# A change to a kernel

A Trainium2 kernel in Tile. Each change is traced through the code before it is run; then its result is given, and at the end why.

## The reference

~~~python
import jax, jax.numpy as jnp
from jax import lax
import numpy as np
D_MODEL = 1024
BATCH = 1
SEQ = 2048
DEPTH = 1
N_META = 16
ATT_HEAD_DIM = 128
ATT_HEADS = D_MODEL // ATT_HEAD_DIM
ATT_WIDTH = ATT_HEADS * ATT_HEAD_DIM
LRU_WIDTH = D_MODEL
LRU_BLOCK_DIM = 64
LRU_BLOCKS = LRU_WIDTH // LRU_BLOCK_DIM
MIX_WIDTH = ATT_WIDTH + LRU_WIDTH
IN_WIDTH = 4 * ATT_WIDTH + 2 * LRU_WIDTH
CONV_WIDTH = 4
LRU_C = 8.0
Q_BLOCK = 128
RMS_EPS = 1e-6
kernel_name = "hymba_stickbreak_rglru_hybrid"
def rmsnorm(x, g):
    xf = x.astype(jnp.float32)
    y = xf * lax.rsqrt(jnp.mean(xf * xf, axis=-1, keepdims=True) + RMS_EPS)
    return (y * g.astype(jnp.float32)).astype(x.dtype)
def stick_breaking_attention(q, k, v):
    B, T, _ = q.shape
    pad = Q_BLOCK - N_META
    Tp = T + pad
    nb = Tp // Q_BLOCK
    scale = 1.0 / np.sqrt(ATT_HEAD_DIM).astype(np.float32)
    def to_heads(t):
        t = jnp.pad(t.astype(jnp.float32), ((0, 0), (pad, 0), (0, 0)))
        return t.reshape(B, Tp, ATT_HEADS, ATT_HEAD_DIM).transpose(0, 2, 1, 3)
    qh, kh, vh = to_heads(q), to_heads(k), to_heads(v)
    q_blocks = qh.reshape(B, ATT_HEADS, nb, Q_BLOCK, ATT_HEAD_DIM).transpose(2, 0, 1, 3, 4)
    kpos = jnp.arange(Tp)
    def one_block(args):
        i, qi = args
        qpos = i * Q_BLOCK + jnp.arange(Q_BLOCK)
        mask = (kpos[None, :] < qpos[:, None]) & (kpos[None, :] >= pad)
        z = jnp.einsum('bhqd,bhkd->bhqk', qi, kh) * scale
        log_beta = jax.nn.log_sigmoid(z)
        log_1m = jnp.where(mask, log_beta - z, 0.0)
        suffix = lax.cumsum(log_1m, axis=3, reverse=True) - log_1m
        w = jnp.where(mask, jnp.exp(log_beta + suffix), 0.0)
        return jnp.einsum('bhqk,bhkd->bhqd', w, vh)
    o = lax.map(one_block, (jnp.arange(nb), q_blocks))
    o = o.transpose(1, 0, 3, 2, 4).reshape(B, Tp, ATT_WIDTH)[:, pad:]
    return o.astype(q.dtype)
def rglru_branch(x, conv_w, conv_b, gate_a_w, gate_a_b, gate_x_w, gate_x_b, lru_lambda):
    B, T, _ = x.shape
    xp = jnp.pad(x, ((0, 0), (CONV_WIDTH - 1, 0), (0, 0)))
    xc = conv_b + sum(xp[:, j:j + T] * conv_w[j] for j in range(CONV_WIDTH))
    xb = xc.reshape(B, T, LRU_BLOCKS, LRU_BLOCK_DIM)
    r = jax.nn.sigmoid(jnp.einsum('btni,nij->btnj', xb, gate_a_w).reshape(B, T, LRU_WIDTH) + gate_a_b)
    i = jax.nn.sigmoid(jnp.einsum('btni,nij->btnj', xb, gate_x_w).reshape(B, T, LRU_WIDTH) + gate_x_b)
    log_a = (LRU_C * r.astype(jnp.float32)) * jax.nn.log_sigmoid(lru_lambda.astype(jnp.float32))
    a = jnp.exp(log_a)
    b = jnp.sqrt(-jnp.expm1(2.0 * log_a)) * (i * xc).astype(jnp.float32)
    def combine(left, right):
        a1, b1 = left
        a2, b2 = right
        return a1 * a2, a2 * b1 + b2
    _, h = lax.associative_scan(combine, (a, b), axis=1)
    return h.astype(x.dtype)
def hybrid_layer(h, pre_g, post_g, w_in, w_out, att_out_g, lru_out_g, conv_w, conv_b,
                 gate_a_w, gate_a_b, gate_x_w, gate_x_b, lru_lambda):
    u = rmsnorm(h, pre_g)
    p = u @ w_in
    A = ATT_WIDTH
    q, k, v, g_att, x_lru, g_lru = jnp.split(p, [A, 2 * A, 3 * A, 4 * A, 4 * A + LRU_WIDTH], axis=-1)
    att = rmsnorm(stick_breaking_attention(q, k, v), att_out_g) * jax.nn.silu(g_att)
    lru = rglru_branch(x_lru, conv_w, conv_b, gate_a_w, gate_a_b, gate_x_w, gate_x_b, lru_lambda)
    lru = rmsnorm(lru, lru_out_g) * jax.nn.silu(g_lru)
    y = jnp.concatenate([att, lru], axis=-1) @ w_out
    return h + rmsnorm(y, post_g)
def setup_inputs(seed: int = 0) -> dict:
    key = jax.random.key(seed)
    ks = jax.random.split(key, 16)
    f32 = jnp.float32
    x = jax.random.normal(ks[0], (BATCH, SEQ, D_MODEL), f32)
    meta_tokens = jax.random.normal(ks[1], (N_META, D_MODEL), f32)
    pre_g = 1.0 + 0.02 * jax.random.normal(ks[2], (DEPTH, D_MODEL), f32)
    post_g = 1.0 + 0.02 * jax.random.normal(ks[3], (DEPTH, D_MODEL), f32)
    w_in = jax.random.normal(ks[4], (DEPTH, D_MODEL, IN_WIDTH), f32) * D_MODEL ** -0.5
    w_out = jax.random.normal(ks[5], (DEPTH, MIX_WIDTH, D_MODEL), f32) * MIX_WIDTH ** -0.5
    att_out_g = 1.0 + 0.02 * jax.random.normal(ks[6], (DEPTH, ATT_WIDTH), f32)
    lru_out_g = 1.0 + 0.02 * jax.random.normal(ks[7], (DEPTH, LRU_WIDTH), f32)
    conv_w = jax.random.normal(ks[8], (DEPTH, CONV_WIDTH, LRU_WIDTH), f32) * CONV_WIDTH ** -0.5
    conv_b = 0.1 * jax.random.normal(ks[9], (DEPTH, LRU_WIDTH), f32)
    gate_a_w = jax.random.normal(ks[10], (DEPTH, LRU_BLOCKS, LRU_BLOCK_DIM, LRU_BLOCK_DIM), f32) * LRU_BLOCK_DIM ** -0.5
    gate_a_b = 0.1 * jax.random.normal(ks[11], (DEPTH, LRU_WIDTH), f32)
    gate_x_w = jax.random.normal(ks[12], (DEPTH, LRU_BLOCKS, LRU_BLOCK_DIM, LRU_BLOCK_DIM), f32) * LRU_BLOCK_DIM ** -0.5
    gate_x_b = 0.1 * jax.random.normal(ks[13], (DEPTH, LRU_WIDTH), f32)
    a_c = jax.random.uniform(ks[14], (DEPTH, LRU_WIDTH), f32, 0.9, 0.999)
    a0 = a_c ** (1.0 / LRU_C)
    lru_lambda = jnp.log(a0) - jnp.log1p(-a0)
    return {"x": x, "meta_tokens": meta_tokens, "pre_g": pre_g, "post_g": post_g,
            "w_in": w_in, "w_out": w_out, "att_out_g": att_out_g, "lru_out_g": lru_out_g,
            "conv_w": conv_w, "conv_b": conv_b, "gate_a_w": gate_a_w, "gate_a_b": gate_a_b,
            "gate_x_w": gate_x_w, "gate_x_b": gate_x_b, "lru_lambda": lru_lambda}
def reference(x, meta_tokens, pre_g, post_g, w_in, w_out, att_out_g, lru_out_g, conv_w, conv_b,
              gate_a_w, gate_a_b, gate_x_w, gate_x_b, lru_lambda):
    B = x.shape[0]
    meta = jnp.broadcast_to(meta_tokens.astype(x.dtype)[None], (B, N_META, D_MODEL))
    h = jnp.concatenate([meta, x], axis=1)
    for l in range(DEPTH):
        h = hybrid_layer(h, pre_g[l], post_g[l], w_in[l], w_out[l], att_out_g[l], lru_out_g[l],
                         conv_w[l], conv_b[l], gate_a_w[l], gate_a_b[l], gate_x_w[l], gate_x_b[l],
                         lru_lambda[l])
    return h[:, N_META:]
_drawn_inputs = setup_inputs
def setup_inputs(seed=0):
    import zlib
    import numpy as np
    out = dict(_drawn_inputs(seed))
    spreads = {}
    factors = {'pre_g': 2.768,
     'post_g': 4.242,
     'att_out_g': 5.473,
     'lru_out_g': 5.939,
     'gate_a_b': 5.026,
     'gate_x_b': 3.06}
    for name, (base, spread) in spreads.items():
        noise = np.random.default_rng([zlib.crc32(name.encode()), seed]).standard_normal(out[name].shape)
        drawn = base * np.exp(spread * noise) if base else spread * noise
        out[name] = __import__('jax').numpy.asarray(drawn.astype(out[name].dtype))
    for name, factor in factors.items():
        out[name] = (out[name] * factor).astype(out[name].dtype)
    return out
~~~

## The kernel

This version passes the check below. Parts that the changes do not touch are left out, as marked.

~~~python
# ... lines 1 to 3 stand in the diff
from concourse import mybir
from concourse.masks import make_identity
F32 = mybir.dt.float32
F32R = mybir.dt.float32r
F16 = mybir.dt.float16
AF = mybir.ActivationFunctionType
ALU = mybir.AluOpType
AX = mybir.AxisListType
PSUM = bass.MemoryType.PSUM
DRAM = bass.MemoryType.DRAM
BF16 = mybir.dt.bfloat16
P = 128
D = 1024
KT = D // P
NM = 16
S = 2048
T = NM + S
H = 8
NQ = S // P
# ... lines 23 to 27 left out
VSC = 2.0 ** -21
WS = 16384.0
NB = 1 + 2 * NQ
CW, CB, GAB, GXB, LAM, LRG, ATG = 0, 32, 40, 48, 56, 64, 72
NPP = 80
# ... lines 33 to 41 left out
def segments(n):
    cols = NM + P * n
    m = -(-cols // 1024)
    base, extra = divmod(n, m)
    sizes = [base] * m
    for j in range(extra):
        sizes[m - 1 - j] += 1
    out, b = [], 0
    for j, s in enumerate(sizes):
        out.append((b, s, j == 0))
        b += s
    return out[::-1]
def hybrid_layer(nc, tc, I, out):
    import contextlib
    act, dve, pool, pe, sp = nc.scalar, nc.vector, nc.gpsimd, nc.tensor, nc.sync
# ... lines 57 to 59 left out
    dram = es.enter_context(tc.tile_pool(name="scratch", bufs=1, space=DRAM))
    al_d = [dram.tile([KT, P, 512], F32, name=f"al_d{g}") for g in range(4)]
    aa_d = [dram.tile([KT, P, 512], F32, name=f"aa_d{g}") for g in range(4)]
    yl_d = dram.tile([S, D], F32, name="yl_d")
    const = es.enter_context(tc.tile_pool(name="const", bufs=1))
    pp = const.tile([P, NPP], F32, name="pp")
# ... lines 66 to 70 left out
    nsp = const.tile([P, KT], F32, name="nsp")
    nsp_m = const.tile([P, KT], F32, name="nsp_m")
    nsp_m2 = const.tile([P, KT], F32, name="nsp_m2")
    rl = const.tile([P, NQ], F32, name="rl")
    ra = const.tile([P, NQ], F32, name="ra")
    acc_l = const.tile([P, S], F32, name="acc_l")
    acc_a = const.tile([P, S], F32, name="acc_a")
    prm = lambda base, j: pp[:, base + j:base + j + 1]
    kp = es.enter_context(tc.tile_pool(name="kqv", bufs=1))
    sg = es.enter_context(tc.tile_pool(name="seg", bufs=2))
    op = es.enter_context(tc.tile_pool(name="o", bufs=2))
    sm = es.enter_context(tc.tile_pool(name="small", bufs=4))
    psz = es.enter_context(tc.tile_pool(name="psz", bufs=2, space=PSUM))
    pso = es.enter_context(tc.tile_pool(name="pso", bufs=1, space=PSUM))
    p1 = contextlib.ExitStack()
    up = p1.enter_context(tc.tile_pool(name="u", bufs=1))
    wp = p1.enter_context(tc.tile_pool(name="w", bufs=2))
    st = p1.enter_context(tc.tile_pool(name="stage", bufs=4))
    p2 = contextlib.ExitStack()
    rp = p2.enter_context(tc.tile_pool(name="rows", bufs=4, side="right"))
    sl = p2.enter_context(tc.tile_pool(name="lstage", bufs=1, side="right"))
    psm = p1.enter_context(tc.tile_pool(name="psm", bufs=2, space=PSUM))
# ... lines 93 to 95 left out
    def frow():
        return sg.tile([P, 1040], F32, name="row", bufs=5)
    def row():
        return rp.tile([P, 1036], F32, name="lrow")
    def stage(tag):
        return (st if tag == "sa" else sl).tile([P, 512], F32, name=tag, bufs=2)
    def load_w(col, home=None, raw=None):
        if raw is None:
            raw = wp.tile([P, KT, P], F32, name="wraw", bufs=1)
        else:
            raw = raw[:, :D].rearrange("p (k c) -> p k c", k=KT)
        if home is None:
            wH = wp.tile([P, KT, P], F16, name="wH", bufs=3)
            wL = wp.tile([P, KT, P], F16, name="wL", bufs=3)
        else:
            wH, wL = (home.bitcast(F16)[:, x * D:(x + 1) * D].rearrange("p (k c) -> p k c", k=KT) for x in range(2))
        sp.dma_start(out=raw, in_=I["w_in"][col])
        m = sm.tile([P, 4], F32, name="wm", bufs=6)
# ... lines 114 to 119 stand in the diff
        dve.tensor_scalar(out=m[:, 1:2], in0=m[:, 1:2], scalar1=1e-30, scalar2=2.0 ** -W_EXP, op0=ALU.max, op1=ALU.mult)
        dve.tensor_scalar(out=m[:, 1:2].bitcast(I32), in0=m[:, 1:2].bitcast(I32), scalar1=0x7F800000, scalar2=None,
                          op0=ALU.bitwise_and)
        dve.reciprocal(out=m[:, 3:4], in_=m[:, 1:2])
# ... lines 124 to 131 stand in the diff
        for kt in range(KT):
            for a, b in ((wH, uH), (wH, uL), (wL, uH)):
# ... lines 134 to 140 stand in the diff
        return t
    def norm_tile(src, rows, t0):
        xt = frow()
        x2 = sg.tile([P, 1024], F32, name="w") if t0 // P % 2 else sg.tile([P, 1024], F32, name="wT", bufs=3)
        sp.dma_start(out=xt[:rows, :D], in_=src)
        ss = sm.tile([P, 1], F32, name="ss")
        act.activation(out=x2[:rows, :D], in_=xt[:rows, :D], func=AF.Square, accum_out=ss[:rows])
        act.activation(out=ss[:rows], in_=ss[:rows], func=AF.Sqrt, bias=eps[:rows], scale=1.0 / D)
        dve.reciprocal(out=ss[:rows], in_=ss[:rows])
        pool.tensor_tensor(out=xt[:rows, :D], in0=xt[:rows, :D], in1=pgt[:rows], op=ALU.mult)
        xh, xl = x2.bitcast(F16)[:, :D], x2.bitcast(F16)[:, D:2 * D]
# ... lines 152 to 154 left out
        if t0 < PE_T:
# ... lines 156 to 159 left out
            act.copy(out=uH[:, :, t0:t0 + rows], in_=z[:, 0, :, :rows])
            dve.tensor_copy(out=uL[:, :, t0:t0 + rows], in_=z[:, 1, :, :rows])
            return
        sp.dma_start_transpose(uH[:, :, t0:t0 + rows], xh[:rows])
        sp.dma_start_transpose(uL[:, :, t0:t0 + rows], xl[:rows])
    KV_CH = [(0, 144), (144, 384), (528, 512), (1040, 512), (1552, 512)]
    kqv = {}
# ... lines 167 to 187 stand in the diff
            kqv["vl"] = sm.tile([P, len(KV_CH)], F32, name="vl", bufs=2)
            kqv["vu"] = unscale(w, 1.0 / VSC)
        v = kqv["v"]
        c0, n = KV_CH[j]
        a = kp.tile([P, 1040], F32, name="va")
        if j == 0:
# ... lines 194 to 200 stand in the diff
        t = stage("sv").bitcast(F16).rearrange("p (x c) -> p x c", x=2)
        act.copy(out=t[:, 0, :n], in_=d)
        dve.tensor_tensor(out=t[:, 1, :n], in0=d, in1=t[:, 0, :n], op=ALU.subtract)
        o = 0
        if j == 0:
            tm = sm.tile([P, P], F16, name="tm", bufs=1)
            pool.memset(tm[:, 3 * NM:], 0.0)
            for x, y in enumerate((0, 0, 1)):
                dve.tensor_copy(out=tm[:, x * NM:(x + 1) * NM], in_=t[:, y, 0:NM])
            sp.dma_start_transpose(v[:, 0:1, :], tm)
            o = NM
        b0, nb = (c0 + o - NM) // P, (n - o) // P
        dve.tensor_scalar(out=kqv["vb"][:, b0:b0 + nb].unsqueeze(2),
                          in0=a[:, 1 + o:1 + n].rearrange("p (b c) -> p b c", c=P)[:, :, P - 1:P],
                          scalar1=kqv["vu"], scalar2=None, op0=ALU.mult)
        for x in range(2):
            sp.dma_start_transpose(v[:, 1 + x * NQ + b0:1 + x * NQ + b0 + nb, :], t[:, x, o:n])
    def z_scale(wq, wk):
# ... lines 219 to 274 stand in the diff
        dve.scalar_tensor_tensor(out=g[:, :n], in0=ps[:, :n], scalar=w, in1=g[:, :n], op0=ALU.mult, op1=ALU.mult)
        return g
    def att_out(h, g, o, vsc):
        cs = slice(g * 512, (g + 1) * 512)
        ot = op.tile([P, 512], F32, name="ot")
        for i in range(4):
            c = slice(i * P, (i + 1) * P)
            act.activation(out=ot[:, c], in_=o[:, c], func=AF.Identity, scale=vsc,
                           bias=kqv["vb"][:, 4 * g + i:4 * g + i + 1])
        sq = op.tile([P, 512], F32, name="sq", bufs=1)
        act.activation(out=sq, in_=ot, func=AF.Square)
        if h == 0:
            pool.tensor_scalar(out=acc_a[:, cs], in0=sq, scalar1=1.0, scalar2=0.0, op0=ALU.mult, op1=ALU.add)
        else:
            pool.tensor_tensor(out=acc_a[:, cs], in0=acc_a[:, cs], in1=sq, op=ALU.add)
# ... lines 290 to 301 stand in the diff
    X_CH = split_chunks(HT, 3)
    def decay():
        lam = pp[:, LAM:LAM + KT]
        y = sm.tile([P, KT], F32, name="y", bufs=1)
        s2 = sm.tile([P, KT], F32, name="s2", bufs=1)
        pol = sm.tile([P, KT], F32, name="pol", bufs=1)
        dve.scalar_tensor_tensor(out=y, in0=lam, scalar=-1.0, in1=lam, op0=ALU.mult, op1=ALU.min)
        act.activation(out=y, in_=y, func=AF.Exp)
        dve.tensor_scalar(out=s2, in0=y, scalar1=2.0, scalar2=None, op0=ALU.add)
# ... lines 311 to 320 left out
        dve.scalar_tensor_tensor(out=nsp, in0=pol, scalar=2.0, in1=y, op0=ALU.mult, op1=ALU.add)
        dve.tensor_scalar(out=nsp, in0=nsp, scalar1=8.0, scalar2=None, op0=ALU.mult)
        dve.tensor_scalar(out=nsp_m, in0=nsp, scalar1=-1.0, scalar2=None, op0=ALU.mult)
        dve.tensor_scalar(out=nsp_m2, in0=nsp, scalar1=-2.0, scalar2=None, op0=ALU.mult)
    def lru_gates_w(c):
        raw = sl.tile([P, 2, P], F32, name="graw", bufs=1)
        gH = sl.tile([P, 2, P], F32R, name="gH", bufs=1)
        gL = sl.tile([P, 2, P], F32R, name="gL", bufs=1)
        sp.dma_start(out=raw, in_=I["gates"][c])
# ... lines 330 to 336 stand in the diff
            if half == 0:
                pool.memset(xs[0][:, 0:3], 0.0)
# ... lines 339 to 400 stand in the diff
                n = min(512 - a, HT - o)
                dve.scalar_tensor_tensor(out=gt[:, a:a + n], in0=hs[half][:, o:o + n], scalar=prm(LRG, c),
                                         in1=gt[:, a:a + n], op0=ALU.mult, op1=ALU.mult)
                a += n
            sp.dma_start(out=al_d[g][c], in_=gt)
    def inv_rms(acc, i0, n, dst, home, pt):
        for g in range(i0, i0 + n, 4):
            b3 = home().bitcast(BF16)
            a = acc[:, g * P:g * P + 512]
            for x in range(3):
                part = b3[:, x * 512:(x + 1) * 512]
                act.copy(out=part, in_=a)
                if x < 2:
                    dve.tensor_tensor(out=a, in0=a, in1=part, op=ALU.subtract)
            for i in range(4):
                for x in range(3):
                    pe.matmul(out=pt[:, g + i:g + i + 1], lhsT=b3[:, x * 512 + i * P:x * 512 + (i + 1) * P], rhs=onesb[:, 0:1],
                              start=(x == 0), stop=(x == 2))
        s = slice(i0, i0 + n)
        act.activation(out=dst[:, s], in_=pt[:, s], func=AF.Sqrt, bias=eps, scale=1.0 / D)
        dve.reciprocal(out=dst[:, s], in_=dst[:, s])
    sp.dma_start(out=pp, in_=I["pp"])
# ... lines 423 to 427 left out
    sp.dma_start(out=pgt, in_=I["pre_g"])
    dve.tensor_reduce(out=gm[:, 0:1], in_=pgt, axis=AX.X, op=ALU.max, apply_absolute_value=True)
    dve.tensor_scalar(out=gm[:, 0:1], in0=gm[:, 0:1], scalar1=1e-15, scalar2=2.0 ** -U_EXP, op0=ALU.max, op1=ALU.mult)
    dve.tensor_scalar(out=ius.bitcast(I32), in0=gm[:, 0:1].bitcast(I32), scalar1=0x7F800000, scalar2=None,
                      op0=ALU.bitwise_and)
    dve.reciprocal(out=gm[:, 3:4], in_=ius)
    pool.tensor_scalar(out=pgt, in0=pgt, scalar1=gm[:, 3:4], scalar2=0.0, op0=ALU.mult, op1=ALU.add)
# ... lines 435 to 449 stand in the diff
    norm_tile(I["meta"], NM, 0)
    done, xdone, xs = 0, 0, []
    for j, (c0, n) in enumerate(KV_CH):
        while NM + P * done < c0 + n:
            norm_tile(I["x"][done * P:(done + 1) * P, :], P, NM + P * done)
            if done < 3:
                prefetch(row() if done == 2 else None, None if done == 2 else row())
            done += 1
        if j == 4:
            gw = lru_gates_w(0)
            hs = lru_mix(0, xs[:1], gw)
        if j == 0:
            wk = take("k0")
        elif j == 1:
            wv, wq, wx = take("v0"), take("q0"), take("xl0")
# ... lines 465 to 476 left out
    def load_wo(half, homes, c0=0, c1=KT):
        ws = []
        for c in range(c0, c1):
            raw = lw["ar"].tile([P, D], F32, name="araw")
            wH, wL = homes(c)
            sp.dma_start(out=raw, in_=I["w_out"][half * D + c * P:half * D + (c + 1) * P, :])
            act.copy(out=wH, in_=raw)
            dve.tensor_tensor(out=wL, in0=raw, in1=wH, op=ALU.subtract)
            ws.append((wH, wL))
        return ws
    lw = {}
    def load_early():
        lw["ar"] = es.enter_context(tc.tile_pool(name="ar", bufs=3, side="right"))
# ... lines 490 to 567 stand in the diff
    psy = es.enter_context(tc.tile_pool(name="psy", bufs=3, space=PSUM))
    def home_wo(c):
        pool = lw["wo"] if c < 2 else wo
        return tuple(pool.tile([P, D], F32R, name=f"wo{x}{c}") for x in "HL")
    def home_att(c):
        if c == 0:
            return tuple(kp.tile([P, D], F32R, name=n) for n in ("kH", "kL"))
        if c == 1:
            return tuple(kp.tile([P, D], F32R, name=n) for n in ("qH", "qL"))
# ... lines 577 to 582 left out
            return tuple(sg.tile([P, D], F32R, name="wT", bufs=3) for _ in range(2))
        return home_wo((8, 9, 0)[c - 5])
    def out_proj(src, tt, ws):
        raw = lw["ar"].tile([P, KT, P], F32, name="araw")
# ... lines 587 to 589 left out
        sp.dma_start(out=raw, in_=src[g][:, :, o * P:(o + 1) * P].rearrange("c p t -> p c t"))
        act.copy(out=aH, in_=raw)
        dve.tensor_tensor(out=aL, in0=raw, in1=aH, op=ALU.subtract)
        for half in range(2):
            ps = psy.tile([P, 512], F32, name="y")
            cs = slice(512 * half, 512 * half + 512)
            k = 0
            for c in range(KT):
                wH, wL = ws[c]
# ... lines 599 to 606 left out
        gt = op.tile([P, 512], F32, name="ot")
        for i in range(12 if g == 2 else 12, 4 * g + 4):
            attend(i, zs, o)
        ot = att_out(H - 1, g, o, vsc)
        att_gate(H - 1, g, None, None, ot, gt)
    for tt in range(NQ):
        for half, cs, ps in out_proj(al_d, tt, ws):
# ... lines 614 to 618 left out
    sp.dma_start(out=pg[:, :D], in_=I["post_g"])
    for tt in range(NQ):
        rs = slice(tt * P, (tt + 1) * P)
# ... lines 622 to 624 left out
        sp.dma_start(out=yl[:, :D], in_=yl_d[rs, :])
        sp.dma_start(out=xt[:, :D], in_=I["x"][rs, :])
        ss = sm.tile([P, 2], F32, name="ss")
        for half, cs, ps in out_proj(aa_d, tt, ws):
# ... lines 629 to 635 left out
        for half in range(2):
# ... lines 637 to 645 left out
    pp = np.concatenate([cw] + [col(f[n][0]) for n in ("conv_b", "gate_a_b", "gate_x_b", "lru_lambda",
                                                       "lru_out_g", "att_out_g")], axis=1)
    ga, gx = (f[n][0].reshape(KT, 2, 64, 64) for n in ("gate_a_w", "gate_x_w"))
    g = np.stack([np.concatenate([ga[:, 0], gx[:, 0]], axis=2), np.concatenate([gx[:, 1], ga[:, 1]], axis=2)], axis=2)
    gates = np.concatenate([g, g], axis=1)
# ... lines 651 to 675 left out
~~~

## The check

Each version is built for the chip and then run in the instruction-level simulator with its race detector on. The run must end, and the outputs must be finite and agree with the reference within bounds. A version can fail by a data race, a semaphore race, a deadlock, NaN or inf, wrong values, a read of memory that it has not written, or a refusal by the build. The simulator fills memory that was never written with NaN and refuses most reads of bytes that still belong to an earlier tile. Tile gives a tile its slot at its first write; tiles of one tag take their slots in the order in which the code first writes them, while other ready work may be reordered; a deadlock over slots is found when the kernel is built.

## Change 1, to the kernel above

~~~diff
--- before.py
+++ after.py
@@ -1,3 +1,4 @@
+import heapq
 import numpy as np
 import concourse.bass as bass
 import concourse.tile as tile
@@ -114,6 +115,7 @@
         dve.tensor_reduce(out=m[:, 0:1], in_=raw, axis=AX.XY, op=ALU.max, apply_absolute_value=True)
         dg = sm.tile([P, P], BF16, name="dg", bufs=1)
         dve.tensor_scalar(out=dg, in0=identb, scalar1=m[:, 0:1], scalar2=None, op0=ALU.mult)
+        yield
         ps = psm.tile([P, 512], F32, name="mm")
         pe.matmul(out=ps[:, :P], lhsT=onesb, rhs=dg, start=True, stop=True)
         dve.tensor_reduce(out=m[:, 1:2], in_=ps[:, :P], axis=AX.X, op=ALU.max)
@@ -124,8 +126,12 @@
         dve.tensor_scalar(out=m[:, 2:3], in0=m[:, 1:2], scalar1=ius, scalar2=None, op0=ALU.mult)
         act.activation(out=wH, in_=raw, func=AF.Copy, scale=m[:, 3:4])
         dve.scalar_tensor_tensor(out=wL, in0=raw, scalar=m[:, 3:4], in1=wH, op0=ALU.mult, op1=ALU.subtract)
-        return wH, wL, m[:, 2:3]
+        yield wH, wL, m[:, 2:3]
     def proj(w, c0, n):
+        for ps in proj_steps(w, c0, n):
+            pass
+        return ps
+    def proj_steps(w, c0, n):
         wH, wL, _ = w
         ps = psm.tile([P, 512], F32, name="mm")
         k = 0
@@ -134,7 +140,7 @@
                 pe.matmul(out=ps[:, :n], lhsT=a[:, kt, :], rhs=b[:, kt, c0:c0 + n],
                           start=(k == 0), stop=(k == 3 * KT - 1))
                 k += 1
-        return ps
+            yield ps
     def unscale(w, f):
         t = sm.tile([P, 1], F32, name="us", bufs=6)
         dve.tensor_scalar(out=t, in0=w[2], scalar1=f, scalar2=None, op0=ALU.mult)
@@ -167,21 +173,21 @@
     def pair(ps, n, hi, lo):
         act.activation(out=hi, in_=ps[:, :n], func=AF.Copy, scale=PSC)
         dve.scalar_tensor_tensor(out=lo, in0=ps[:, :n], scalar=PSC, in1=hi, op0=ALU.mult, op1=ALU.subtract)
-    def k_chunk(h, w, j):
+    def k_chunk(h, w, j, ps=None):
         if j == 0:
             kqv["kH"] = kp.tile([P, T], F16, name="kH")
             kqv["kL"] = kp.tile([P, T], F16, name="kL")
         c0, n = KV_CH[j]
-        pair(proj(w, c0, n), n, kqv["kH"][:, c0:c0 + n], kqv["kL"][:, c0:c0 + n])
-    def q_chunk(h, w, j):
+        pair(ps or proj(w, c0, n), n, kqv["kH"][:, c0:c0 + n], kqv["kL"][:, c0:c0 + n])
+    def q_chunk(h, w, j, ps=None):
         if j == 0:
             kqv["qH"] = kp.tile([P, S], F16, name="qH")
             kqv["qL"] = kp.tile([P, S], F16, name="qL")
         c0, n = KV_CH[j]
         if j == 0:
             c0, n = NM, n - NM
-        pair(proj(w, c0, n), n, kqv["qH"][:, c0 - NM:c0 - NM + n], kqv["qL"][:, c0 - NM:c0 - NM + n])
-    def v_chunk(h, w, j):
+        pair(ps or proj(w, c0, n), n, kqv["qH"][:, c0 - NM:c0 - NM + n], kqv["qL"][:, c0 - NM:c0 - NM + n])
+    def v_chunk(h, w, j, ps=None):
         if j == 0:
             kqv["v"] = kp.tile([P, NB, P], F16, name="v")
             kqv["vb"] = sm.tile([P, NQ], F32, name="vb", bufs=2)
@@ -194,7 +200,7 @@
             pool.memset(a[:, 0:1], 0.0)
         else:
             dve.tensor_copy(out=a[:, 0:1], in_=kqv["vl"][:, j - 1:j])
-        act.activation(out=a[:, 1:n + 1], in_=proj(w, c0, n)[:, :n], func=AF.Copy, scale=VSC)
+        act.activation(out=a[:, 1:n + 1], in_=(ps or proj(w, c0, n))[:, :n], func=AF.Copy, scale=VSC)
         dve.tensor_copy(out=kqv["vl"][:, j:j + 1], in_=a[:, n:n + 1])
         d = a[:, 520:520 + n]
         pool.tensor_tensor(out=d, in0=a[:, 0:n], in1=a[:, 1:n + 1], op=ALU.subtract)
@@ -219,56 +225,68 @@
         t = sm.tile([P, 1], F32, name="zs", bufs=2)
         dve.tensor_scalar(out=t, in0=wq[2], scalar1=wk[2], scalar2=-SCALE / PSC ** 2, op0=ALU.mult, op1=ALU.mult)
         return t
-    def attend(i, zs, o):
-        kH, kL, qH, qL, v = (kqv[n] for n in ("kH", "kL", "qH", "qL", "v"))
-        qs = slice(i * P, i * P + P)
-        ocol = slice((i % 4) * P, (i % 4) * P + P)
-        segs = segments(i + 1)
-        prev = None
-        for si, (b0, nb, meta) in enumerate(segs):
-            s0 = 0 if meta else NM + P * b0
-            m0 = NM if meta else 0
-            L = P * nb + m0
-            parts = 1 if L <= 512 else 2
-            n = L // parts
-            z = psz.tile([P, 2, 512], F32, name="z")
-            for a in range(parts):
-                c = slice(s0 + a * n, s0 + (a + 1) * n)
+    class Seg:
+        def __init__(self, i, si, b0, nb, meta, n):
+            self.i, self.si, self.b0, self.nb, self.meta, self.last = i, si, b0, nb, meta, si == n - 1
+            self.m0 = NM if meta else 0
+            self.s0 = 0 if meta else NM + P * b0
+            self.L = P * nb + self.m0
+        def scores(self):
+            kH, kL, qH, qL = (kqv[n] for n in ("kH", "kL", "qH", "qL"))
+            qs = slice(self.i * P, self.i * P + P)
+            self.parts = 1 if self.L <= 512 else 2
+            n = self.n = self.L // self.parts
+            self.z = z = psz.tile([P, 2, 512], F32, name="z")
+            for a in range(self.parts):
+                c = slice(self.s0 + a * n, self.s0 + (a + 1) * n)
                 for x, (l, r) in enumerate(((qH, kH), (qH, kL), (qL, kH))):
                     pe.matmul(out=z[:, a, :n], lhsT=l[:, qs], rhs=r[:, c], start=(x == 0), stop=(x == 2))
-            om = frow()
-            act.activation(out=om[:, :L].rearrange("p (a c) -> p a c", a=parts), in_=z[:, :parts, :n], func=AF.Sigmoid,
-                           scale=zs)
-            if si == 0:
+        def products(self, zs, prev):
+            L, nb, m0, om = self.L, self.nb, self.m0, frow()
+            act.activation(out=om[:, :L].rearrange("p (a c) -> p a c", a=self.parts), in_=self.z[:, :self.parts, :self.n],
+                           func=AF.Sigmoid, scale=zs)
+            if self.si == 0:
                 pool.affine_select(out=om[:, L - P:L], in_=om[:, L - P:L], pattern=[[-1, P]],
                                    compare_op=ALU.is_gt, fill=1.0, base=0, channel_multiplier=1)
             dve.tensor_tensor_scan(out=om[:, 0:L][:, ::-1], data0=om[:, 0:L][:, ::-1], data1=om[:, 0:L][:, ::-1],
-                                   initial=WS if si == 0 else prev, op0=ALU.mult, op1=ALU.bypass)
-            prev = om[:, 0:1]
-            nt = 2 * nb + (1 if meta else 0)
+                                   initial=WS if self.si == 0 else prev, op0=ALU.mult, op1=ALU.bypass)
+            nt = 2 * nb + (1 if self.meta else 0)
             w = sg.tile([P, 16 * P], F16, name="w", bufs=2)
-            r0 = P if meta else 0
+            r0 = P if self.meta else 0
             hi, lo = w[:, r0:r0 + nb * P], w[:, r0 + nb * P:r0 + 2 * nb * P]
-            if meta:
+            if self.meta:
                 pool.memset(w[:, 3 * NM:P], 0.0)
                 mv = w[:, 0:4 * NM].rearrange("p (x c) -> p x c", c=2 * NM)
                 act.copy(out=mv[:, :, 0:NM], in_=om[:, 0:NM].unsqueeze(1).broadcast_to([P, 2, NM]))
                 dve.tensor_tensor(out=w[:, NM:2 * NM], in0=om[:, 0:NM], in1=w[:, 0:NM], op=ALU.subtract)
             act.copy(out=hi, in_=om[:, m0:L])
             dve.tensor_tensor(out=lo, in0=om[:, m0:L], in1=hi, op=ALU.subtract)
-            wT = sg.tile([P, 16, P], F16, name="wT", bufs=3)
-            sp.dma_start_transpose(wT[:, :nt, :], w[:, :nt * P])
+            self.wT = sg.tile([P, 16, P], F16, name="wT", bufs=3)
+            sp.dma_start_transpose(self.wT[:, :nt, :], w[:, :nt * P])
+            self.t0 = nt - 2 * nb
+            return om[:, 0:1]
+        def output(self, o):
+            v, wT, nb, b0 = kqv["v"], self.wT, self.nb, self.b0
             prods = []
-            if meta:
+            if self.meta:
                 prods.append((v[:, 0, :], wT[:, 0, :]))
-            t0 = nt - 2 * nb
             for b in range(nb):
                 vH, vL = v[:, 1 + b0 + b, :], v[:, 1 + NQ + b0 + b, :]
-                tH, tL = wT[:, t0 + b, :], wT[:, t0 + nb + b, :]
+                tH, tL = wT[:, self.t0 + b, :], wT[:, self.t0 + nb + b, :]
                 prods += [(vH, tH), (vH, tL), (vL, tH)]
+            c = slice((self.i % 4) * P, (self.i % 4) * P + P)
             for x, (l, r) in enumerate(prods):
-                pe.matmul(out=o[:, ocol], lhsT=l, rhs=r, start=(si == 0 and x == 0),
-                          stop=(si == len(segs) - 1 and x == len(prods) - 1))
+                pe.matmul(out=o[:, c], lhsT=l, rhs=r, start=(self.si == 0 and x == 0),
+                          stop=(self.last and x == len(prods) - 1))
+    def tile_segs(i):
+        segs = segments(i + 1)
+        return [Seg(i, si, *t, len(segs)) for si, t in enumerate(segs)]
+    def attend(i, zs, o):
+        prev = None
+        for sg_ in tile_segs(i):
+            sg_.scores()
+            prev = sg_.products(zs, prev)
+            sg_.output(o)
     def silu(ps, n, w, tag):
         g = stage(tag)
         act.activation(out=g[:, :n], in_=ps[:, :n], func=AF.Sigmoid, scale=w)
@@ -290,12 +308,12 @@
         return ot
     def att_gate_early(h, g, w, us):
         sp.dma_start(out=aa_d[g][h], in_=silu(proj(w, NM + 512 * g, 512), 512, us, "sa"))
-    def att_gate(h, g, w, us, ot, gt=None):
+    def att_gate(h, g, w, us, ot, gt=None, ps=None):
         if w is None:
             gt = gt or stage("sa")
             sp.dma_start(out=gt, in_=aa_d[g][h])
         else:
-            gt = silu(proj(w, NM + 512 * g, 512), 512, us, "sa")
+            gt = silu(ps or proj(w, NM + 512 * g, 512), 512, us, "sa")
         dve.scalar_tensor_tensor(out=gt, in0=ot, scalar=prm(ATG, h), in1=gt, op0=ALU.mult, op1=ALU.mult)
         sp.dma_start(out=aa_d[g][h], in_=gt)
     HT = T // 2
@@ -330,7 +348,7 @@
         act.copy(out=gH, in_=raw)
         dve.tensor_tensor(out=gL, in0=raw, in1=gH, op=ALU.subtract)
         return gH, gL
-    def lru_x(c, m, w, us, xs):
+    def lru_x(c, m, w, us, xs, ps=None):
         half, j = divmod(m, 3)
         if j == 0:
             xs.append(row())
@@ -339,62 +357,80 @@
             else:
                 dve.tensor_copy(out=xs[1][:, 0:3], in_=xs[0][:, HT:HT + 3])
         a, n = X_CH[j]
-        ps = proj(w, half * HT + a, n)
+        ps = ps or proj(w, half * HT + a, n)
         act.activation(out=xs[half][:, 3 + a:3 + a + n], in_=ps[:, :n], func=AF.Copy, scale=us)
-    def lru_mix(c, xs, gw, left=None):
-        xcs, rs, ss = [], [], []
-        for xl in xs:
-            xc = row()
+    class Mix:
+        def __init__(self, c, xs, gw, left=None):
+            self.c, self.xs, self.gw, self.left, self.xcs, self.rs, self.cs = c, xs, gw, left, [], [], {}
+        def conv(self, m):
+            c, xl, xc = self.c, self.xs[m], row()
+            self.xcs.append(xc)
             dve.tensor_scalar(out=xc[:, :HT], in0=xl[:, 0:HT], scalar1=prm(CW, 4 * c), scalar2=prm(CB, c),
                               op0=ALU.mult, op1=ALU.add)
             for j in range(1, 4):
                 dve.scalar_tensor_tensor(out=xc[:, :HT], in0=xl[:, j:j + HT], scalar=prm(CW, 4 * c + j),
                                          in1=xc[:, :HT], op0=ALU.mult, op1=ALU.add)
-            R = frow()
-            for a, n in X_CH:
-                gH, gL = gw
-                for blk in range(2):
-                    own, oth = (slice(0, 64), slice(64, P))[::1 - 2 * blk]
-                    cs = sl.tile([P, X_CH[0][1]], F32R, name=f"cs{blk}", bufs=1)
-                    act.copy(out=cs[own, :n], in_=xc[own, a:a + n])
-                    dve.tensor_tensor(out=cs[oth, :n], in0=xc[own, a:a + n], in1=cs[own, :n], op=ALU.subtract)
-                    ps = psm.tile([P, 512], F32, name="gg", bufs=1)
-                    pe.matmul(out=ps[:, :n], lhsT=gH[:, blk, :], rhs=cs[:, :n], start=True, stop=False)
-                    pe.matmul(out=ps[:, :n], lhsT=gL[:, blk, :], rhs=cs[:, :n], start=False, stop=True)
-                    act.activation(out=R[own, a:a + n], in_=ps[own, :n], func=AF.Sigmoid, bias=pp[own, GAB + c:GAB + c + 1])
-                    act.activation(out=xl[own, a:a + n], in_=ps[oth, :n], func=AF.Sigmoid, bias=pp[oth, GXB + c:GXB + c + 1])
-            pool.tensor_tensor(out=xc[:, :HT], in0=xc[:, :HT], in1=xl[:, :HT], op=ALU.mult)
-            xcs.append(xc)
-            rs.append(R)
-        for R in rs:
-            s = frow()
-            act.activation(out=s[:, :HT], in_=R[:, :HT], func=AF.Tanh, scale=nsp[:, c:c + 1])
-            ss.append(s)
-        for xl, R, s in zip(xs, rs, ss):
-            act.activation(out=xl[:, :HT], in_=R[:, :HT], func=AF.Exp, scale=nsp_m[:, c:c + 1])
-            act.activation(out=R[:, :HT], in_=R[:, :HT], func=AF.Exp, scale=nsp_m2[:, c:c + 1])
-            dve.scalar_tensor_tensor(out=s[:, :HT], in0=R[:, :HT], scalar=1.0, in1=s[:, :HT], op0=ALU.add, op1=ALU.mult)
-        for s in ss:
-            act.activation(out=s[:, :HT], in_=s[:, :HT], func=AF.Sqrt)
-        for a_t, xc, s in zip(xs, xcs, ss):
-            half = 0 if left is None else 1
-            pool.tensor_tensor(out=xc[:, :HT], in0=xc[:, :HT], in1=s[:, :HT], op=ALU.mult)
-            init = left[:, HT - 1:HT] if half else 0.0
-            left = xc
-            dve.tensor_tensor_scan(out=xc[:, :HT], data0=a_t[:, :HT], data1=xc[:, :HT], initial=init,
-                                   op0=ALU.mult, op1=ALU.add)
-            act.activation(out=s[:, :HT], in_=xc[:, :HT], func=AF.Square)
-            lo = 0 if half else NM
-            dst = acc_l[:, half * HT + lo - NM:half * HT + HT - NM]
-            if c == 0:
-                pool.tensor_scalar(out=dst, in0=s[:, lo:HT], scalar1=1.0, scalar2=0.0, op0=ALU.mult, op1=ALU.add)
-            else:
-                pool.tensor_tensor(out=dst, in0=dst, in1=s[:, lo:HT], op=ALU.add)
-        return xcs
-    def lru_gate(c, w, us, hs):
-        for g in range(4):
+        def gate_in(self, m, k):
+            (a, n), blk = X_CH[k // 2], k % 2
+            own, oth = (slice(0, 64), slice(64, P))[::1 - 2 * blk]
+            xc = self.xcs[m]
+            self.cs[m, k] = cs = sl.tile([P, X_CH[0][1]], F32R, name=f"cs{blk}", bufs=1)
+            act.copy(out=cs[own, :n], in_=xc[own, a:a + n])
+            dve.tensor_tensor(out=cs[oth, :n], in0=xc[own, a:a + n], in1=cs[own, :n], op=ALU.subtract)
+        def gate_out(self, m, k):
+            (a, n), blk, c = X_CH[k // 2], k % 2, self.c
+            own, oth = (slice(0, 64), slice(64, P))[::1 - 2 * blk]
+            if k == 0:
+                self.rs.append(frow())
+            cs, R, xl = self.cs.pop((m, k)), self.rs[m], self.xs[m]
+            gH, gL = self.gw
+            ps = psm.tile([P, 512], F32, name="gg", bufs=1)
+            pe.matmul(out=ps[:, :n], lhsT=gH[:, blk, :], rhs=cs[:, :n], start=True, stop=False)
+            pe.matmul(out=ps[:, :n], lhsT=gL[:, blk, :], rhs=cs[:, :n], start=False, stop=True)
+            act.activation(out=R[own, a:a + n], in_=ps[own, :n], func=AF.Sigmoid, bias=pp[own, GAB + c:GAB + c + 1])
+            act.activation(out=xl[own, a:a + n], in_=ps[oth, :n], func=AF.Sigmoid, bias=pp[oth, GXB + c:GXB + c + 1])
+            if k == 5:
+                xc = self.xcs[m]
+                pool.tensor_tensor(out=xc[:, :HT], in0=xc[:, :HT], in1=xl[:, :HT], op=ALU.mult)
+        def ends(self):
+            c, ss, left = self.c, [], self.left
+            for R in self.rs:
+                s = frow()
+                act.activation(out=s[:, :HT], in_=R[:, :HT], func=AF.Tanh, scale=nsp[:, c:c + 1])
+                ss.append(s)
+            for xl, R, s in zip(self.xs, self.rs, ss):
+                act.activation(out=xl[:, :HT], in_=R[:, :HT], func=AF.Exp, scale=nsp_m[:, c:c + 1])
+                act.activation(out=R[:, :HT], in_=R[:, :HT], func=AF.Exp, scale=nsp_m2[:, c:c + 1])
+                dve.scalar_tensor_tensor(out=s[:, :HT], in0=R[:, :HT], scalar=1.0, in1=s[:, :HT], op0=ALU.add, op1=ALU.mult)
+            for s in ss:
+                act.activation(out=s[:, :HT], in_=s[:, :HT], func=AF.Sqrt)
+            for a_t, xc, s in zip(self.xs, self.xcs, ss):
+                half = 0 if left is None else 1
+                pool.tensor_tensor(out=xc[:, :HT], in0=xc[:, :HT], in1=s[:, :HT], op=ALU.mult)
+                init = left[:, HT - 1:HT] if half else 0.0
+                left = xc
+                dve.tensor_tensor_scan(out=xc[:, :HT], data0=a_t[:, :HT], data1=xc[:, :HT], initial=init,
+                                       op0=ALU.mult, op1=ALU.add)
+                act.activation(out=s[:, :HT], in_=xc[:, :HT], func=AF.Square)
+                lo = 0 if half else NM
+                dst = acc_l[:, half * HT + lo - NM:half * HT + HT - NM]
+                if c == 0:
+                    pool.tensor_scalar(out=dst, in0=s[:, lo:HT], scalar1=1.0, scalar2=0.0, op0=ALU.mult, op1=ALU.add)
+                else:
+                    pool.tensor_tensor(out=dst, in0=dst, in1=s[:, lo:HT], op=ALU.add)
+            return self.xcs
+    def lru_mix(c, xs, gw, left=None):
+        mix = Mix(c, xs, gw, left)
+        for m in range(len(xs)):
+            mix.conv(m)
+            for k in range(6):
+                mix.gate_in(m, k)
+                mix.gate_out(m, k)
+        return mix.ends()
+    def lru_gate(c, w, us, hs, gs=range(4), ps=None):
+        for g in gs:
             t0 = NM + 512 * g
-            gt = silu(proj(w, t0, 512), 512, us, "sl")
+            gt = silu(ps or proj(w, t0, 512), 512, us, "sl")
             a = 0
             while a < 512:
                 half, o = divmod(t0 + a, HT)
@@ -435,15 +471,31 @@
     ctile = {"q": 0, "k": 8, "v": 16, "ga": 24, "xl": 32, "gl": 40}
     order = ["k0", "v0", "q0", "xl0"]
     for h in range(H):
-        order += [f"gl{h}", f"ga{h}"][::1 if h else -1]
+        order += [f"{x}{h}" for x in ("gl", "ga")]
         if h + 1 < H:
-            order += [f"{x}{h + 1}" for x in ("xl", "k", "v", "q")]
+            order += [f"{x}{h + 1}" for x in ("xl", "k", "q", "v")]
+    order[4:7] = ["xl1", "ga0", "gl0"]
     loaded, cursor = {}, [0]
     def prefetch(home=None, raw=None):
         if cursor[0] < len(order):
             o = order[cursor[0]]
-            loaded[o] = load_w(ctile[o[:-1]] + int(o[-1]), home, raw)
             cursor[0] += 1
+            parts = load_w(ctile[o[:-1]] + int(o[-1]), home, raw)
+            next(parts)
+            loaded[o] = next(parts)
+    def prefetch_steps():
+        if cur.get("loading"):
+            clk.at(1.0, prefetch_steps)
+            return
+        cur["loading"] = True
+        o = order[cursor[0]]
+        cursor[0] += 1
+        parts = load_w(ctile[o[:-1]] + int(o[-1]))
+        next(parts)
+        def rest():
+            loaded[o] = next(parts)
+            cur["loading"] = False
+        clk.at(LAG_W, rest)
     def take(name):
         return loaded.pop(name)
     prefetch()
@@ -490,78 +542,220 @@
         lw["wo"] = es.enter_context(tc.tile_pool(name="woe", bufs=1, side="right"))
         return load_wo(1, lambda c: tuple(lw["wo"].tile([P, D], F32R, name=f"wo{x}{c}") for x in "HL"), 0, 2)
     NJ = len(KV_CH)
-    def lru_first(c):
-        w = take(f"xl{c}")
-        us = unscale(w, 1.0)
-        prefetch()
-        xs = []
-        for m in range(6):
-            lru_x(c, m, w, us, xs)
-        return xs
+    class Clock:
+        def __init__(self):
+            self.t, self.todo, self.n = 0.0, [], 0
+        def at(self, dt, f):
+            heapq.heappush(self.todo, (self.t + dt, self.n, f))
+            self.n += 1
+        def run(self):
+            while self.todo and self.todo[0][0] <= self.t:
+                heapq.heappop(self.todo)[2]()
+        def flush(self):
+            while self.todo:
+                t, _, f = heapq.heappop(self.todo)
+                self.t = max(self.t, t)
+                f()
+    clk = Clock()
+    LAG_W = 14.0
+    def task(w, c0, n, after):
+        for ps in proj_steps(w, c0, n):
+            clk.t += 3 * n / 2400
+            yield
+        after(ps)
+    def call(f):
+        f()
+        return
+        yield
+    def mix_steps(mix, m, lag, gap, then=None):
+        mix.conv(m)
+        mix.gate_in(m, 0)
+        mix.gate_in(m, 1)
+        def out(k):
+            mix.gate_out(m, k)
+            clk.t += 0.3
+            if k + 2 < 6:
+                mix.gate_in(m, k + 2)
+            if k < 5:
+                clk.at(gap, lambda: out(k + 1))
+            elif then:
+                clk.at(gap, then)
+        clk.at(lag, lambda: out(0))
+    def weave(h, zs, vsc, fill, fill_us):
+        segs = [x for i in range(NQ) for x in tile_segs(i)]
+        cost = [3.1 * x.L / 1000 + 1.2 for x in segs]
+        pe_us = sum((3 * x.L + 3 * P * x.nb) / 2400 for x in segs)
+        pace = (fill_us + pe_us) / sum(cost)
+        due, nz, no, prev, o = clk.t, 0, 0, None, None
+        ready = []
+        while no < len(segs):
+            clk.run()
+            if no < nz and segs[no].i < len(vready) and clk.t >= max(ready[no], vready[segs[no].i]):
+                x = segs[no]
+                if x.i % 4 == 0 and x.si == 0:
+                    o = pso.tile([P, 512], F32, name="o")
+                x.output(o)
+                clk.t += 3 * P * x.nb / 2400
+                no += 1
+                if x.i % 4 == 3 and x.last:
+                    ots[h, x.i // 4] = att_out(h, x.i // 4, o, vsc)
+                continue
+            if nz < len(segs) and clk.t >= due and nz - no < 4:
+                x = segs[nz]
+                x.scores()
+                prev = x.products(zs, prev if x.si else None)
+                clk.t += 3 * x.L / 2400
+                ready.append(clk.t + 8.0 + 0.0048 * x.L)
+                due = max(due, clk.t - 6.0) + pace * cost[nz]
+                nz += 1
+                continue
+            if fill and next(fill[0], 0) == 0:
+                fill.pop(0)
+            elif not fill:
+                t = [max(ready[no], vready[segs[no].i])] if no < nz else []
+                if nz < len(segs) and nz - no < 4:
+                    t.append(due)
+                if clk.todo:
+                    t.append(clk.todo[0][0])
+                clk.t = max(clk.t, min(t))
+    ots, nxt, vready = {}, {}, []
+    def head_tasks(h):
+        c = h + 1
+        wv, wg, wl = (lambda: cur["v"]), (lambda: cur["ga"]), (lambda: cur["gl"])
+        def start(x, name):
+            def f():
+                if x == "gl" and h:
+                    assert cur["hs of"] == h
+                cur[x] = take(name)
+                cur["u" + x] = unscale(cur[x], 1.0)
+            return call2(f)
+        def ga(g):
+            return late(lambda: task(cur["ga"], NM + 512 * g, 512,
+                                     lambda ps: gate_when(h, g, ps)))
+        def gl(g):
+            return late(lambda: task(cur["gl"], NM + 512 * g, 512,
+                                     lambda ps: lru_gate(h, None, cur["ugl"], cur["hs"], [g], ps)))
+        def xl(m):
+            half, j = divmod(m, 3)
+            a, n = X_CH[j]
+            return late(lambda: task(cur["xl"], half * HT + a, n,
+                                     lambda ps: lru_x(c, m, None, cur["uxl"], nxt["xs"], ps)))
+        def v(j):
+            def after(ps):
+                v_chunk(h, cur["v"], j, ps)
+                vready[:] += [clk.t + 9.0] * (KV_CH[j][1] // P)
+            return late(lambda: task(cur["v"], *KV_CH[j], after))
+        def conv(m):
+            def f():
+                if m == 0:
+                    nxt["mix"] = Mix(c, nxt["xs"], lru_gates_w(c))
+                    mix_steps(nxt["mix"], 0, 12.0, 4.0)
+            return call2(f)
+        f = []
+        vready.clear()
+        if h:
+            f += [v(j) for j in range(NJ)]
+            f += [call2(prefetch_steps)]
+            f += [start("gl", f"gl{h}"), start("ga", f"ga{h}")]
+            f += [gl(0), gl(1), ga(0), gl(2), gl(3), call2(prefetch_steps), ga(1)]
+            f += [start("xl", f"xl{c}"), xl(0), xl(1), xl(2), ga(2), ga(3), call2(prefetch_steps)]
+            f += [conv(0), xl(3), xl(4), xl(5), call2(prefetch_steps)]
+        else:
+            vready[:] = [0.0] * NQ
+            f += [start("xl", "xl1"), xl(0), xl(1), start("ga", "ga0"), ga(0), xl(2), xl(3), ga(1), xl(4), xl(5),
+                  call2(prefetch_steps), start("gl", "gl0"), gl(0), gl(1), ga(2), ga(3), call2(prefetch_steps),
+                  gl(2), gl(3), call2(prefetch_steps), conv(0)]
+        return f
+    def call2(f):
+        def g():
+            f()
+            return
+            yield
+        return g()
+    def late(f):
+        yield from f()
+    def gate_when(h, g, ps):
+        gt = silu(ps, 512, cur["uga"], "sa")
+        def f():
+            if (h, g) not in ots:
+                clk.at(1.0, f)
+                return
+            ot = ots.pop((h, g))
+            dve.scalar_tensor_tensor(out=gt, in0=ot, scalar=prm(ATG, h), in1=gt, op0=ALU.mult, op1=ALU.mult)
+            sp.dma_start(out=aa_d[g][h], in_=gt)
+        f()
+    def between(h):
+        cur["k"] = take(f"k{h}")
+        mix = nxt["mix"]
+        def end():
+            cur["hs"] = mix.ends()
+            cur["hs of"] = h
+        def second():
+            if len(mix.rs) == 1 and not mix.cs:
+                mix_steps(mix, 1, 6.0, 2.6, end)
+            else:
+                clk.at(1.0, second)
+        clk.at(0.0, second)
+        f = [late(lambda j=j: task(cur["k"], *KV_CH[j], lambda ps: k_chunk(h, cur["k"], j, ps))) for j in range(NJ)]
+        f += [call2(lambda: cur.__setitem__("q", take(f"q{h}"))), call2(prefetch_steps)]
+        f += [late(lambda j=j: task(cur["q"], *KV_CH[j], lambda ps: q_chunk(h, cur["q"], j, ps))) for j in range(NJ)]
+        while f:
+            clk.run()
+            if next(f[0], 0) == 0:
+                f.pop(0)
+        prefetch_steps()
+        cur["v"] = take(f"v{h}")
     prefetch()
     prefetch()
-    for h in range(H):
-        if h:
-            hs = lru_mix(h, xs, lru_gates_w(h))
-        else:
-            hs += lru_mix(0, xs[1:], gw, hs[0])
-        if h:
-            wk = take(f"k{h}")
-            prefetch()
-            for j in range(NJ):
-                k_chunk(h, wk, j)
-            wv = take(f"v{h}")
-            prefetch()
-            for j in range(NJ):
-                v_chunk(h, wv, j)
-            wq = take(f"q{h}")
-            prefetch()
-            for j in range(NJ):
-                q_chunk(h, wq, j)
-        else:
-            wg = take("ga0")
-            prefetch()
-            for g in range(4):
-                att_gate_early(0, g, wg, unscale(wg, 1.0))
+    prefetch()
+    hs += lru_mix(0, xs[1:], gw, hs[0])
+    cur = {"v": wv, "k": wk, "q": wq, "hs": hs}
+    with tc.manual_schedule(engines={mybir.EngineType.PE}):
+        for h in range(H - 1):
+            if h:
+                between(h)
+            zs = z_scale(cur["q"], cur["k"])
+            vsc = unscale(cur["v"], 1.0 / (VSC * WS))
+            nxt["xs"] = []
+            fill = head_tasks(h)
+            weave(h, zs, vsc, fill, 82.0 if h else 61.5)
+            while fill:
+                clk.run()
+                if next(fill[0], 0) == 0:
+                    fill.pop(0)
+            if h == 0:
+                cur["v"] = None
+        between(H - 1)
+        clk.flush()
+    wv, wq, wk, hs = cur["v"], cur["q"], cur["k"], cur["hs"]
+    for h in (H - 1,):
+        for j in range(NJ):
+            v_chunk(h, wv, j)
         zs = z_scale(wq, wk)
         vsc = unscale(wv, 1.0 / (VSC * WS))
-        last = h == H - 1
+        last = True
         def gates():
             wl = take(f"gl{h}")
-            prefetch()
             lru_gate(h, wl, unscale(wl, 1.0), hs)
-            if h == 0:
-                return None, None
             wg = take(f"ga{h}")
-            usg = unscale(wg, 1.0)
-            prefetch()
-            return wg, usg
+            return wg, unscale(wg, 1.0)
         ots = []
-        for g in range(4):
+        for g in range(2):
             o = pso.tile([P, 512], F32, name="o")
             for i in range(4 * g, 4 * g + 4):
                 attend(i, zs, o)
             ots.append(att_out(h, g, o, vsc))
-            if g == 1:
-                wg, usg = gates()
-                if last:
-                    inv_rms(acc_l, 0, NQ, rl, row, psm.tile([P, 512], F32, name="mm"))
-                    break
-            if g:
-                att_gate(h, g - 1, wg, usg, ots[g - 1])
-        if last:
-            for g in range(2):
-                att_gate(h, g, wg, usg, ots[g])
-            p2.close()
-            early = load_early()
-            o = pso.tile([P, 512], F32, name="o")
-            for i in range(8, 12):
-                attend(i, zs, o)
-            for g in range(2, 4):
-                att_gate_early(h, g, wg, usg)
-        else:
-            att_gate(h, 3, wg, usg, ots[3])
-            xs = lru_first(h + 1)
+        wg, usg = gates()
+        inv_rms(acc_l, 0, NQ, rl, row, psm.tile([P, 512], F32, name="mm"))
+        for g in range(2):
+            att_gate(h, g, wg, usg, ots[g])
+        p2.close()
+        early = load_early()
+        o = pso.tile([P, 512], F32, name="o")
+        for i in range(8, 12):
+            attend(i, zs, o)
+        for g in range(2, 4):
+            att_gate_early(h, g, wg, usg)
     p1.close()
     wo = es.enter_context(tc.tile_pool(name="wo", bufs=1))
     at = es.enter_context(tc.tile_pool(name="a", bufs=2))
~~~

### Trace

1. Hunks in order.
   - `heapq` import.
   - `load_w` becomes a generator with two yields (tags wraw, wm, dg, mm, wH, wL).
   - `proj_steps` yields after each `kt`, with its bank `mm` open.
   - k/q/v chunks take `ps=None`.
   - `attend` is split into `Seg.scores/products/output` (z, row, w, wT, o).
   - `att_gate`, `lru_x` and `lru_gate` take `ps`.
   - `lru_mix` becomes `Mix` (lrow, cs0, cs1, gg, row).
   - The weight `order` is changed and `prefetch_steps` is added.
   - The head loop becomes `weave`, `between` and `clk` under `manual_schedule` for PE. Head 7 stays plain.

2. Python level. `next(parts)` runs to the bare `yield` after `dg`; the second call returns the tuple. `proj` drains eight yields and returns `ps`. `ps or proj(...)` tests a tile for truth, as `gt = gt or stage("sa")` already does. `Mix.__init__` unpacks seven names from seven values. `vready[:] +=` does not rebind `vready`. Loops over `j` bind `j=j`. `next(fill[0], 0) == 0` is true only on exhaustion, since the generators yield None.

3. Weight order. It reads k0 v0 q0 xl0 xl1 ga0 gl0 k1 q1 v1 gl1 ga1 xl2 k2 q2 v2 and so on, ending gl7 ga7. The first `prefetch()` plus the three in the norm loop load four, with xl0 in a `row()` home. Three more load xl1, ga0, gl0. Weave 0 loads k1, q1, v1. `between(1)` loads gl1 (after the k tasks) and ga1. Weave 1 loads xl2, k2, q2, v2. Head 6 ends at v7 and `between(7)` takes gl7 and ga7, so `order[cursor[0]]` never overruns.

4. Is each weight loaded before `take`? One load takes `LAG_W` = 14 us. q1 is taken after the k tasks, 8*3*2064/2400 = 20.6 us, and v1 after about 41 us. ga1 starts at the end of `between(1)`; its take follows the v tasks, 20.6 us later. xl2 starts before gl, and six tasks of 5.1 us come before `start("xl")`. `clk.run()` precedes each step, so `rest` has run.

5. Can wH (3 slots) deadlock against a fixed PE order? wH(L) needs the last use of L-3. The next load's `wraw` (1 slot) needs wH(L), so PE's matmul on `dg` for L+1 must follow the last use of L-3. For k1, L-3 is xl1, finished by xl(5) before the call. For q1, ga0 finishes at ga(3); for v1, gl0 at gl(3). For gl1, k1 is finished; for ga1, q1; for xl2, v1; for k2, gl1 after gl(3); for q2, ga1 after ga(3); for v2, xl2 after xl(5). Each call follows the releasing use.

6. `mm` has two slots. One task is open at a time, and `rest` may insert one short bank between its `kt` steps. The open bank and the short one make two, and the previous one is already handed to its consumer. Interleaving is in different banks, so no `start` clears the other's bits: the Trainium skill limits that clear to the written bank.

7. wT has three slots but `nz - no < 4` lets four segments run ahead. The transpose of segment n+3 waits for output(n). On PE, scores(n+3) needs only z (2 slots), released by the Sigmoid of n+1. That needs a `row` slot, and its w and wT need output(n-2), already issued. scores(n+4) is held until output(n) is issued. No cycle.

8. `row` has five slots. R0 and R1 are held until `ends`, which adds s0 and s1. `prev` keeps one `om` until the next scan. At the worst point R0, R1 and om(n+3) are held, leaving two for s0 and s1. `ends` uses no later PE work and frees them before om(n+4), next in code order. Closed.

9. Could held gate tiles block PE? `gate_when` holds `sa` (2) until `ots` has the group; `ot` (2) is held until the gate. Head 0: 26 segments cost 86, PE 43.8 us, pace 1.22. Groups end near 20, 41, 73 and 114 us; ga(0..3) come near 16, 37, 74 and 83. At most ga2 and ga3 hold `sa`. For later heads ga comes near 47, 71, 103 and 110 against groups near 25, 50–65, 90–105 and 140. Neither two-slot tag is asked for a third before release.

10. Lrow, four slots. Head 0 code order: xs'0, xs'1, then xc'0, which needs an old `hs` row; gl(0..3) all precede `conv(0)`. Later heads go xs'0, xc'0, xs'1; `ends` freed two rows and the gl gates freed the others. `lru_x` m=3 copies `xs[0][:, HT:HT + 3]` after `conv(0)` for later heads. Gate writes cover columns 0..1031, so 1032..1034 survive. The conv reads columns 0..1034, all written by xl 0..2 and the 3-column pad.

11. `cs0`/`cs1`: two are primed, and each `out(k)` reads k before `gate_in(k + 2)` rewrites its slot. `second` waits for `len(mix.rs) == 1 and not mix.cs`; cs empties only at k=5. The list in `Mix` keeps its identity when `nxt["xs"] = []` rebinds.

12. Does `assert cur["hs of"] == h` hold? After `conv(0)` half 0 takes about 34 us, then about 24 us for half 1 and `ends`: 58, a few more with overshoot. From conv in head 0 to the gl start lie the tail wait (over 8), 41 and 20.6, about 70. Later heads have 10 more. It holds.

13. v and k replacement. kH/kL/qH/qL are rewritten in `between`, after all scores. `v_chunk` j=0 creates a new `v` after all old outputs; new outputs require `segs[no].i < len(vready)`, and entries 1+3+4+4+4 = 16 follow the chunk's code. `vb` has two slots. `us` takes five per head from six slots, so `vsc` outlives its weave. `wm` has six slots, and in heads 1 to 7 k's scale is read before the sixth later load.

14. Accumulation in `o`: outputs run in segment order, with start at `self.si == 0 and x == 0` and stop at `self.last`. The last seg of each fourth tile calls `att_out` before the next `o`. Same arithmetic as before.

15. Exit: `clk.flush()` runs the pending ga7 load, `ends` and late gates before `cur["hs"]` is read and before `ots = []`. Head 7 then follows the old path. The body of `manual_schedule` is not printed, and lines 465 to 476 are left out.

16. Weighing: no place yields a fault. The riskiest are the fixed PE order against the wH, `sa` and `ot` slots, closed by placing each `prefetch_steps` after the releasing tasks and by the pacing in `weave`. The forecast is a pass; a build deadlock over slots is the leading alternative.

Verdict before the run: it passes the check (chance of passing: 77 in 100).

### Result

The version gave wrong values.

~~~text
output 0 (1, 2048, 1024): relative error 1.693e-01 (under 2e-2 is asked for); farthest at (0, 77, 633): -13.75154972076416 for 0.7240251898765564
~~~

## Trying a fix

The message reports output 0 at row 77, column 633: -13.75154972076416 for 0.7240251898765564, at relative error 1.693e-01. Row 77 is in query tile 0. `q_chunk` at j == 0 replaces KV_CH[0] = (0, 144) by (NM, n - NM) = (16, 128), and its own `proj` starts at column 16. Change 1 supplies `ps` instead, from `task(cur["q"], *KV_CH[j], ...)` in `between`, which projects columns 0 to 143. `pair` takes `ps[:, :128]`, so qH and qL columns 0 to 127 hold tokens 0 to 127 where tokens 16 to 143 belong. Heads 1 to 7 attend with these queries in tile 0. The repair can start the j == 0 task at NM with 128 columns; doing so in `between` restores the former product. The k, v, xl, gl and ga tasks match their consumers' columns.

~~~diff
--- before.py
+++ after.py
@@ -699,5 +699,6 @@
         f = [late(lambda j=j: task(cur["k"], *KV_CH[j], lambda ps: k_chunk(h, cur["k"], j, ps))) for j in range(NJ)]
         f += [call2(lambda: cur.__setitem__("q", take(f"q{h}"))), call2(prefetch_steps)]
-        f += [late(lambda j=j: task(cur["q"], *KV_CH[j], lambda ps: q_chunk(h, cur["q"], j, ps))) for j in range(NJ)]
+        q_ch = [(NM, KV_CH[0][1] - NM)] + KV_CH[1:]
+        f += [late(lambda j=j: task(cur["q"], *q_ch[j], lambda ps: q_chunk(h, cur["q"], j, ps))) for j in range(NJ)]
         while f:
             clk.run()
~~~

The first q task now yields 128 columns from column 16, as `q_chunk` reads them, so tile 0 gets its own queries in heads 1 to 7. Tiles and slots are unchanged. The modelled clock advances 8 * 3 * 16 / 2400 = 0.16 us less per `between`, which could shift a marginal issue order, but the weight loads keep about 6 us of margin. One wrong tile in sixteen suits an error near 0.17, so a second hidden fault is unlikely. Chance of passing: 94 in 100.

The patched version passed the check.

The pass confirms the cause and the patch cures it: chunk 0 of `q` is projected over the columns that `q_chunk` stores. It adds no order and gives up nothing of the change. It does not show that the clock's margins hold for other timings (the patched version was not run on a chip). No other printed task needs the same mend.

## Why change 1 failed

The deciding rule comes from the code: the range that the producer projects must equal the range that the consumer labels. Before the change `q_chunk` called `proj(w, c0, n)` after its own adjustment of `c0` and `n`, so one pair of numbers served both. The run reported neither a race nor NaN, and the wrong column range is fixed when the kernel is built, so a chip would compute the same wrong queries (not run).

The trace in hindsight. Step 2 went wrong. It checked `ps or proj(...)` only for the truth value of a tile, and the loops for the binding of `j`. It did not ask whether a supplied `ps` holds the columns that the replaced call would have produced.

Step 13 treated `between` only as a matter of when `qH` and `qL` are replaced. No step ran `q_chunk` for j = 0. Reading `*KV_CH[j]` beside `c0, n = NM, n - NM` would have shown the difference, and the same comparison clears `k_chunk` and `v_chunk`.

Step 14's "Same arithmetic as before" holds for the accumulation in `o` only, since the queries that feed the scores had changed. In step 3, `between(7)` loads gl7 and ga7; `gates()` takes them later. The pace in step 9 is 105.34 / 85.96, or 1.225, so its 1.22 is slightly low, which has no bearing on the fault.

Step 16's "no place yields a fault" and its forecast of a pass were false. It named a build deadlock over slots as the leading alternative; the version was built and ran to its end, and the fault lay in a column range.

To carry over. When a change moves a projection out of a consumer and passes its result in, compare the start and width given to the producer with those the consumer uses after its own adjustments, for each consumer and each chunk, above all a chunk that the consumer treats apart from the rest.
